# A change to a kernel

A Trainium2 kernel in Tile. Each change is traced through the code before it is run; then its result is given, and at the end why.

## The inputs

From the reference program:

~~~python
D_MODEL = 1024
BATCH = 1
SEQ = 512
DEPTH = 1
D_MIX = D_MODEL
D_GROUP = D_MIX // 4
HEAD_DIM = 64
N_HEADS = D_GROUP // HEAD_DIM
Q_BLOCK = 128
RWKV_LORA = 32
CONV_WIDTH = 4
LRU_C = 8.0
RMS_EPS = 1e-6
GN_EPS = 64e-5
N_RWKV_SHIFT = 3 * D_GROUP + 2 * RWKV_LORA
N_IN = 14 * D_GROUP + N_HEADS + 2 * RWKV_LORA
DEPTH_2 = 2
GRID_W = 64
CTX_LEN = 256
N_MIXERS = 4
GROUP_W = D_MODEL // N_MIXERS
MIX_W = N_MIXERS * GROUP_W
N_FOURIER = GROUP_W // HEAD_DIM
N_DIFF = GROUP_W // HEAD_DIM
DIFF_QK = HEAD_DIM // 2
DIFF_V = HEAD_DIM
N_NA = GROUP_W // HEAD_DIM
NA_KH_MAX = 8
NA_KW = 16
N_GMLP = GROUP_W // HEAD_DIM
CHUNK = 128
D_FF = 2816
CONV_W = 3
ROPE_BASE = 10000.0
EPS = 1e-6
IN_W = GROUP_W + 3 * GROUP_W + 3 * GROUP_W + 2 * GROUP_W
_drawn_inputs = setup_inputs
def setup_inputs(seed=0):
    out = dict(first_inputs(seed))
    for name, value in second_inputs(seed + 1).items():
        if name != "x":
            out[name + "_2"] = value
    return out
def setup_inputs(seed=0):
    import zlib
    import numpy as np
    out = dict(_drawn_inputs(seed))
    spreads = {}
    factors = {'rwkv_w2': 8.0,
     'rwkv_a0': 4.527,
     'rwkv_a2': 4.866,
     'rwkv_k_k': 4.205,
     'rwkv_k_a': 3.335,
     'rwkv_ln_g': 4.309,
     'rwkv_ln_b': 8.0,
     'lru_b_a': 8.0,
     'lru_b_x': 8.0,
     'g_mix_2': 8.0,
     'g_ffn_2': 6.663,
     'diff_qn_2': 8.0,
     'diff_kn_2': 8.0,
     'diff_lam_2': 8.0,
     'diff_subln_2': 64.0,
     'na_qn_2': 8.0,
     'na_kn_2': 8.0,
     'na_rpb_2': 64.0,
     'gmlp_norm_2': 8.0,
     'gmlp_b_2': 8.0,
     'ffn_conv_b_2': 7.089}
    for name, (base, spread) in spreads.items():
        noise = np.random.default_rng([zlib.crc32(name.encode()), seed]).standard_normal(out[name].shape)
        drawn = base * np.exp(spread * noise) if base else spread * noise
        out[name] = jnp.asarray(drawn.astype(out[name].dtype))
    for name, factor in factors.items():
        out[name] = (out[name] * factor).astype(out[name].dtype)
    return out
~~~

## The kernel

This version passes the check below. Parts that the changes do not touch are left out, as marked.

~~~python
import math
from contextlib import ExitStack, contextmanager
import numpy as np
import concourse.bass as bass
import concourse.tile as tile
from concourse import mybir
F32 = mybir.dt.float32
F32R = mybir.dt.float32r
BF16 = mybir.dt.bfloat16
AF = mybir.ActivationFunctionType
ALU = mybir.AluOpType
AX = mybir.AxisListType
P = 128
D = 1024
KT = 8
N = 512
NC_ = 256
G = 256
H = 4
DFF = 2816
NFF = 22
FF_CHUNKS = ((0, 6), (6, 6), (12, 5), (17, 5))
NEG = -1e30
KW0 = math.exp(-0.5)
RMS_EPS = 1e-6
GN_EPS = 64e-5
WIN0 = (0, 8, 24, 32)
W_BUFS = dict(wr=3, wh=2, wl=2)
N_BUFS = 5
K_A, K_B = 2, 3
B_ORDER = "rw sq st fq fo lr ad ga"
M_ORDER = ("d0 a0 n0 e1 d1 na a1 gm fo", "d0 a0 n0 e1 d1 na a1 gm fo")
B_LANES = dict(rw=18, at=5, qkv=9, wa=4)
M_LANES = dict(d=6, na=4)
M_BANKS = dict(dz=3, da="dz", nz=2, nf="nz", dt=1, nt="dt", ft="dt")
C1 = dict(norm_g=8, mu=7, w0=2, a0=2, k_k=2, k_a=2, r_k=2, ln_g=2, ln_b=2,
          conv0=2, conv1=2, conv2=2, conv3=2, conv_b=2, b_a=2, b_x=2, lam=2,
          final_g=8, b_forget=1)
C2 = dict(b_ada=48, g_mix=8, g_ffn=8, fc0=44, fc1=44, fc2=44, fcb=44, subln=1, nqn=1, nkn=1, gn=2)
R2 = dict(dqn=32, dkn=32, dlam=128)
def _offsets(spec):
    off, o = {}, 0
    for k, n in spec.items():
        off[k] = (o, n)
        o += n
    return off, o
C1_OFF, C1_N = _offsets(C1)
C2_OFF, C2_N = _offsets(C2)
R2_OFF, R2_N = _offsets(R2)
class Stream:
    def __init__(self, name, n, xd, idx, off):
        self.name, self.n, self.nt, self.idx, self.off = name, n, n // P, idx, off
        self.xd = xd
        self.x = self.y = self.r1 = None
class Kern:
    def __init__(self, ctx, tc, a, out, taps=None):
        self.ctx, self.tc, self.nc, self.a, self.out = ctx, tc, tc.nc, a, out
        self.taps = taps or {}
        self.uid = 0
        pool = lambda name, **k: ctx.enter_context(tc.tile_pool(name=name, bufs=1, **k))
        self.cp = pool("const")
        self.xp = pool("xp")
        self.hp = pool("hp")
        self.wp = pool("wp")
        self.sm = pool("sm")
        self.np = pool("np")
        self.psm = pool("psm", space=bass.MemoryType.PSUM)
        self.dp = pool("dp", space=bass.MemoryType.DRAM)
        self.lane = "n"
        self.weng, self.late = None, False
        self.ntag = "mm"
    def nm(self, s="t"):
        self.uid += 1
        return f"{s}{self.uid}"
    @contextmanager
    def phase(self, name, banks, lanes):
        with self.tc.tile_pool(name="ps_" + name, bufs=1, space=bass.MemoryType.PSUM, reuse_waits="tile") as psp, \
                self.tc.tile_pool(name="wk_" + name, bufs=1, reuse_waits="tile") as work:
            self.psp, self.work, self.banks, self.lanes = psp, work, banks, lanes
            yield
    def ps(self, shape, tag):
        if tag == "ff":
            self.uid += 1
            tag = "mm" if self.uid % 4 == 0 else tag
        if isinstance(self.banks.get(tag), str):
            tag = self.banks[tag]
        if tag == "mm":
            return self.psm.tile(shape, F32, name=self.nm("ps"), tag="mm", bufs=2)
        return self.psp.tile(shape, F32, name=self.nm("ps"), tag=tag, bufs=self.banks[tag])
    def t2(self, n=512):
        if self.lane == "n":
            t = self.np.tile([P, 512], F32, name=self.nm("t2"), tag="t2", bufs=N_BUFS)
        else:
            t = self.work.tile([P, 512], F32, name=self.nm("t2"), tag="t2" + self.lane, bufs=self.lanes[self.lane])
        return t if n == 512 else t[:, :n]
    def small(self, shape, dt=F32, tag=None, bufs=8):
        return self.sm.tile(shape, dt, name=self.nm("sm"), tag=tag or "sm" + self.lane, bufs=bufs)
    def dma(self, out, in_):
        if out.dtype == F32R:
            out = out.bitcast(F32)
        if in_.dtype == F32R:
            in_ = in_.bitcast(F32)
        self.nc.sync.dma_start(out, in_)
    def tap(self, name, src):
        if name in self.taps:
            self.nc.sync.dma_start(self.taps[name], src)
    def copy(self, out, in_):
        self.nc.any.tensor_copy(out, in_)
    def split(self, hi, lo, src, eng=None):
        self.nc.scalar.copy(hi, src)
        (eng or self.nc.vector).tensor_tensor(lo, src, hi.bitcast(F32), ALU.subtract)
    def weights(self, dram, nk):
        w, parts = nk * P, []
        for q in range(2):
            raw, hi, lo = (self.wtile(t, F32 if t == "wr" else F32R)[:, :w] for t in ("wr", "wh", "wl"))
            self.dma(raw, dram[:, q * w : (q + 1) * w])
            self.split(hi, lo, raw, self.weng)
            parts.append((hi, lo))
        return parts
    def wtile(self, tag, dt=F32):
        return self.wp.tile([P, 1024], dt, name=self.nm(tag), tag=tag, bufs=W_BUFS[tag])
# ... lines 122 to 141 left out
    def proj_b(self, dram, groups, tag="mm", at=None):
        nc = self.nc
        parts = self.weights(dram, KT)
        def step(bank, lhs, b, i, k, start, stop):
            fh, fl = lhs[2 * b + i]
            hi, lo = parts[k // 4]
            wh, wl = (t[:, (k % 4) * 256 : (k % 4 + 1) * 256] for t in (hi, lo))
            nc.tensor.matmul(bank[:, i], fh(k), wh, start=start, stop=False)
            nc.tensor.matmul(bank[:, i], fh(k), wl, start=False, stop=False)
            nc.tensor.matmul(bank[:, i], fl(k), wh, start=False, stop=stop)
        for q, (lhs, evac) in enumerate(groups):
            lhs = lhs() if callable(lhs) else lhs
            nb = len(lhs) // 2
            if at is not None:
                banks = [self.ps([P, 2, 256], tag) for _ in range(nb)]
                for k in range(KT):
                    if q == 0 and k in at:
                        at[k]()
                    for b in range(nb):
                        for i in range(2):
                            step(banks[b], lhs, b, i, k, k == 0 and i == 0, k == KT - 1 and i == 1)
                for b in range(nb):
                    evac(b, banks[b])
                continue
            for b in range(nb):
                bank = self.ps([P, 2, 256], tag)
                for i in range(2):
                    for k in range(KT):
                        step(bank, lhs, b, i, k, k == 0, k == KT - 1)
                evac(b, bank)
    def rsqrt(self, v, new):
        nc = self.nc
        y, t = new(), new()
        nc.scalar.activation(t, v, AF.Ln)
        nc.scalar.activation(y, t, AF.Exp, scale=-0.5)
        nc.vector.tensor_tensor(t, y, y, ALU.mult)
        nc.vector.scalar_tensor_tensor(t, v, -0.5, t, ALU.mult, ALU.mult)
        nc.vector.scalar_tensor_tensor(y, t, 1.5, y, ALU.add, ALU.mult)
        return y
    def rstd_small(self, ss, scale, eps, post=1.0):
        m = ss.shape[1]
        new = lambda: self.small([P, 16])[:, :m]
        v = new()
        self.nc.vector.tensor_scalar(v, ss, scale, eps, ALU.mult, ALU.add)
        y = self.rsqrt(v, new)
        if post != 1.0:
            self.nc.vector.tensor_scalar_mul(y, y, post)
        return y
    def consts(self):
        nc, cp, a = self.nc, self.cp, self.a
        ld = lambda key, shape, src=None: self._ld(cp, key, shape, src)
        self.ident = ld("ident", [P, P])
        self.c1 = ld("cols1", [P, C1_N])
        self.ones = cp.tile([P, P], F32, name="ones")
        nc.vector.memset(self.ones, 1.0)
        self.zero = cp.tile([P, 1], F32, name="zero")
        nc.vector.memset(self.zero, 0.0)
        self.hsum = ld("hsum", [P, P])
        self.caus = cp.tile([P, 2, P], BF16, name="caus")
        self.identb = cp.tile([P, P], BF16, name="identb")
        nc.vector.tensor_copy(self.identb, self.ident)
        self.identr = cp.tile([P, P], F32R, name="identr")
        nc.vector.tensor_copy(self.identr, self.ident)
    def consts2(self):
        cp = self.cp
        self.cs64 = self._ld(cp, "cs64", [P, 256])
    def _ld(self, pool, key, shape, src=None, name=None):
        t = pool.tile(shape, F32, name=name or key)
        self.dma(t, self.a[key] if src is None else src)
        return t
    def col1(self, key, j=0):
        o, n = C1_OFF[key]
        return self.c1[:, o + j : o + j + 1]
    def add_sq(self, s, k, key="ss", scale=1.0):
        sq = self.t2(s.n)
        self.nc.scalar.activation(sq, s.x[:, k, :], AF.Square, scale=scale)
        if k == 0:
            setattr(s, key, sq)
        else:
            acc = getattr(s, key)
            self.nc.vector.tensor_tensor(acc, acc, sq, ALU.add)
    def mean_sq(self, s, sums):
        nc = self.nc
        ss = self.ps([P, 4], self.ntag)[:, : s.nt]
        for t in range(s.nt):
            nc.tensor.matmul(ss[:, t : t + 1], sums[:, t * P : (t + 1) * P], self.ones[:, 0:1], start=True, stop=True)
        v = self.small([P, 4])[:, : s.nt]
        nc.vector.tensor_scalar(v, ss, 1.0 / D, RMS_EPS, ALU.mult, ALU.add)
        return v
    def spread(self, s, r):
        tp = self.ps([P, s.n], self.ntag)
        for t in range(s.nt):
            self.nc.tensor.matmul(tp[:, t * P : (t + 1) * P], r[:, t : t + 1].to_broadcast([P, P]), self.ident,
                                  start=True, stop=True)
        out = self.t2(s.n)
        self.copy(out, tp)
        return out
    def rstd(self, s):
        self.rstd_a(s)
        self.rstd_b(s)
    def rstd_a(self, s):
        s.rt = self.rsqrt(self.mean_sq(s, s.ss), lambda: self.small([P, 4])[:, : s.nt])
    def rstd_b(self, s):
        s.r = self.spread(s, s.rt)
    def norm_split(self, s, gcol, hH, hL, mcol=None):
        nc = self.nc
        for k in range(KT):
            t = self.t2(s.n)
            nc.vector.scalar_tensor_tensor(t, s.x[:, k, :], gcol(k), s.r, ALU.mult, ALU.mult)
            if mcol is None:
                self.split(hH[:, k, :], hL[:, k, :], t)
            else:
                nc.scalar.activation(hH[:, k, :], t, AF.Identity, bias=mcol(k))
                nc.vector.scalar_tensor_tensor(hL[:, k, :], t, mcol(k), hH[:, k, :].bitcast(F32),
                                               ALU.add, ALU.subtract)
    def xy(self, s):
        pool = self.xp if s.n == N else self.cxp
        return pool.tile([P, KT, s.n], F32, name=self.nm("xy"), tag="xy" + s.name, bufs=1)
    def load_x(self, s):
        s.x = self.xy(s)
        for k in range(0, KT, 2):
            self.dma(s.x[:, k : k + 2], s.xd[:, k : k + 2])
        for k in range(KT):
            self.add_sq(s, k)
    def store_x(self, s):
        s.xd = self.dp.tile([P, KT, s.n], F32, name=self.nm("xd"), tag="xd" + s.name, bufs=2)
        for k in range(0, KT, 2):
            self.dma(s.xd[:, k : k + 2], s.x[:, k : k + 2])
    def res(self, s, d):
        t = self.t2(s.n)
        self.dma(t, s.xd[:, d])
        return t
    def h_tiles(self, n, s="x"):
        pool = self.hp if n == N else self.cxp
        hH = pool.tile([P, KT, n], F32R, name=self.nm("hH"), tag="hH" + s, bufs=1)
        hL = pool.tile([P, KT, n], F32R, name=self.nm("hL"), tag="hL" + s, bufs=1)
        return hH, hL
    def transpose(self, out, in_):
        k = in_.partition_size() if hasattr(in_, "partition_size") else in_.shape[0]
        self.nc.tensor.transpose(out, in_, self.ident[:k, :k])
    def first_block(self, s, con, filler):
# ... lines 283 to 304 left out
        self.cxp = self.ctx.enter_context(self.tc.tile_pool(name="cxp", bufs=1))
# ... lines 306 to 312 left out
        def con_norm():
            self.rstd_b(con)
            self.modulated(con, 0, 0)
        for c, step in enumerate((lambda: self.load_x(con), lambda: self.rstd_a(con), con_norm, None)):
            def ev(j, q, acc, c=c):
                d = 2 * c + j
                nc.vector.tensor_tensor(x[:, d, :], self.res(s, d), acc, ALU.add)
                self.add_sq(s, d)
                self.add_sq(s, d, "sg", self.col1("final_g", d))
# ... lines 322 to 342 left out
    def final_norm(self, s):
        s.r1 = self.spread(s, s.r1)
        for k in range(KT):
            self.nc.vector.scalar_tensor_tensor(s.x[:, k, :], s.x[:, k, :], self.col1("final_g", k), s.r1,
                                                ALU.mult, ALU.mult)
        self.store_x(s)
    def gates(self, which):
        for row, c in which:
            def ev(j, s, acc, row=row):
                g = self.t2()
                self.nc.scalar.activation(g, acc, AF.Silu)
                y = self.y[:, row + j, :]
                self.nc.vector.tensor_tensor(y, y, g, ALU.mult)
            self.proj_a(self.a["win1"][c], [self.hx], ev)
    def qkv(self, cq, ck, cv):
        nc, a = self.nc, self.a
        self.lane = "qkv"
        qt, kt, v = ([self.t2() for _ in range(2)] for _ in range(3))
        self.proj_a(a["win1"][cq], [self.hx],
                    lambda j, s, acc: nc.scalar.activation(qt[j], acc, AF.Copy, scale=0.125))
        self.proj_a(a["win1"][ck], [self.hx], lambda j, s, acc: self.copy(kt[j], acc))
        self.proj_b(a["win1"][cv], [(self.lhs_x, lambda b, bank: self.copy(
            v[b].rearrange("p (i d) -> p i d", i=2), bank))])
        rows = lambda t, h: t[h // 2][h % 2 * 64 : h % 2 * 64 + 64]
        return (lambda h: rows(qt, h)), (lambda h: rows(kt, h)), lambda i: v[i // 2][:, (i % 2) * 256 : (i % 2) * 256 + 256]
    def flip(self, p, nk, tag):
        tp = self.ps([P, 512], tag)
        for kt in range(nk):
            self.transpose(tp[:, kt * P : (kt + 1) * P], p[:, kt * P : (kt + 1) * P])
        pt = self.t2()
        self.copy(pt[:, : nk * P], tp[:, : nk * P])
        return pt
    def pv_pair(self, pts, vals, g, out, grid=None, tag="at"):
        acc = self.ps([P, P], tag)
        for kt, v in enumerate(vals):
            for i in range(2):
                h = 2 * g + i
                self.nc.tensor.matmul(acc[64 * i : 64 * i + 64, :], v[:, h * 64 : h * 64 + 64],
                                      pts[i][:, kt * P : (kt + 1) * P], start=(kt == 0), stop=(kt == len(vals) - 1))
        self.copy(out, acc if grid is None else grid(acc))
    def fox(self, qkv):
        nc = self.nc
        qp, kt, v = qkv
        self.lane = "at"
        for qt in range(4):
            nk = (qt + 1) * P
            pts = []
            for h in range(H):
# ... lines 391 to 396 left out
                m, sums = self.small([P, 1]), self.small([P, 1])
                nc.vector.tensor_reduce(m, z[:, :nk], AX.X, ALU.max, negate=True)
                p = self.t2(nk)
                nc.scalar.activation(p, z[:, :nk], AF.Exp, bias=m, accum_out=sums)
                nc.vector.reciprocal(sums, sums)
                nc.vector.tensor_scalar(p, p, sums, None, ALU.mult)
                pts.append(self.flip(p, qt + 1, "at"))
# ... lines 404 to 406 left out
    def stick(self, qkv):
# ... lines 408 to 410 left out
        for qt in range(4):
            nk = (qt + 1) * P
            pts = []
            for h in range(H):
# ... lines 415 to 419 left out
                keep = self.t2(nk)
                nc.scalar.activation(keep, z[:, :nk], AF.Sigmoid, scale=-1.0)
                nc.scalar.activation(beta, z[:, :nk], AF.Sigmoid)
                nc.vector.tensor_tensor_scan(keep[:, ::-1], keep[:, ::-1],
# ... lines 424 to 429 left out
    def rwkv(self):
# ... lines 431 to 437 left out
        masks = work.tile([P, 704], BF16, name="masks")
# ... lines 439 to 448 left out
        def shift(acc, i):
            t = self.t2()
            nc.scalar.activation(t, acc, AF.Copy, scale=omu[:, i : i + 1])
            nc.vector.scalar_tensor_tensor(t[:, 1:N], acc[:, 0 : N - 1], self.col1("mu", i), t[:, 1:N],
                                           ALU.mult, ALU.add)
            return t
        low = {}
        def ev_low(j, s, acc):
# ... lines 457 to 459 left out
            else:
# ... lines 461 to 470 left out
                self.cumr = self.work.tile([P, 512], F32R, name="cumr")
# ... lines 472 to 477 left out
        fs = {}
        for key, c, i0 in (("r", 8, 0), ("k", 9, 2), ("v", 10, 4)):
            def ev(j, s, acc, key=key, i0=i0):
                fs[key, j] = shift(acc, i0 + j)
# ... lines 482 to 484 left out
    def rwkv_pair(self, hp, r, k, v, low, lora, gmask, lmask):
# ... lines 486 to 489 left out
        big = lambda tag, dt=F32, bufs=1: work.tile([P, 8, P], dt, name=self.nm(tag), tag=tag, bufs=bufs)
        kk = self.t2()
        nc.scalar.activation(kk, k, AF.Copy, scale=col("k_k"))
# ... lines 493 to 518 left out
        nc.scalar.activation(fac, fac, AF.Exp, scale=-KW0)
# ... lines 520 to 523 left out
        nc.scalar.activation(ea, sg, AF.Exp, scale=-KW0)
        er = self.t2()
        nc.scalar.activation(er, cs, AF.Exp, scale=-KW0)
        eb = cs
        nc.scalar.activation(eb, cs, AF.Exp, scale=KW0)
# ... lines 529 to 538 left out
        ar = work.tile([P, 4, 2, P], F32, name=self.nm("ar"), tag="ar", bufs=1)
# ... lines 540 to 555 left out
        gb = work.tile([P, 8, 2, P], F32, name=self.nm("gb"), tag="gb", bufs=1)
# ... lines 557 to 559 left out
        for h in range(2):
            c = slice(h * 64, h * 64 + 64)
            ga = t4(self.t2())
            for src in (be, ka):
                for b in range(0, 4, 2):
# ... lines 565 to 568 left out
                    u = slice(4 * h + b, 4 * h + b + 2)
                    if src is be:
                        nc.vector.tensor_tensor(gb[:, u], g, gm(2), ALU.mult)
                    else:
# ... lines 573 to 579 left out
        cu = work.tile([P, 8, 64], F32, name=self.nm("cu"), tag="cu", bufs=1)
        cl = work.tile([P, 8, 64], F32, name=self.nm("cl"), tag="cl", bufs=1)
# ... lines 582 to 587 left out
        def prod(lhs, rhs):
            out = self.ps([P, 4, 64], "rw")
            for b in range(4):
                for q in halves:
                    nc.tensor.matmul(out[q, b], lhs[q, b], rhs(q, b), start=True, stop=True)
            return out
        gd = [work.tile([P, 4, 64], F32, name=self.nm("gd"), tag="gd", bufs=2) for _ in range(2)]
# ... lines 595 to 614 left out
        for h, us in enumerate(hs):
# ... lines 616 to 623 left out
            for b in range(4):
                nc.tensor.matmul(px[lo, b], xx[hi, b], cu[hi, 4 * h + b], start=True, stop=True)
            nc.scalar.activation(up[lo, us, hi], px[lo], AF.Copy, scale=-1.0)
        up0 = self.ps([P, 4, 2, 64], "rw")
        for h in range(2):
            for b in range(4):
                nc.tensor.matmul(up0[:, b, h], up[:, 4 * h + b], z[:, b, h], start=True, stop=True)
        u0 = self.t2().rearrange("p (b h i) -> p b h i", b=4, h=2)
        nc.scalar.activation(u0, up0, AF.Copy, scale=-1.0)
        atp = self.ps([P, 4, P], "rw")
        for h in range(2):
# ... lines 635 to 637 left out
        at = self.t2().rearrange("p (b t) -> p b t", b=4)
        nc.scalar.activation(at, atp, AF.Copy, scale=-1.0)
        yt = self.t2()
        y4 = yt.rearrange("p (b h i) -> p b h i", b=4, h=2)
        st = None
        for b in range(4):
            if st is None:
                u = u0[:, 0]
            else:
                upz = self.ps([P, 2, 64], "rw")
                nc.tensor.matmul(upz, at[:, b, :], st, start=True, stop=True)
                u = work.tile([P, 2, 64], F32, name=self.nm("u"), tag="u", bufs=2)
                nc.vector.tensor_tensor(u, u0[:, b], upz, ALU.add)
            if b < 3:
# ... lines 652 to 655 left out
                sn = work.tile([P, P], F32, name=self.nm("sn"), tag="sn", bufs=3)
                if st is None:
                    nc.vector.scalar_tensor_tensor(sn, sp, fac[:, b : b + 1], self.hsum, ALU.mult, ALU.mult)
                else:
# ... lines 660 to 662 left out
            for h in range(2):
                un = 4 * h + b
                nc.tensor.matmul(yp[:, h], gk[:, un], tk("v", h, b), start=(h == 0), stop=False)
                nc.tensor.matmul(yp[:, h], gb[:, un, 1, :], u[:, h], start=False, stop=(h == 1 and st is None))
            if st is not None:
                nc.tensor.matmul(yp.rearrange("p h i -> p (h i)"), ar[:, b, 1, :], st, start=False, stop=True)
            nc.scalar.copy(y4[:, b], yp)
# ... lines 670 to 676 left out
        sq = self.t2()
        nc.scalar.activation(sq, yt, AF.Square)
        var = self.small([P, 8])
        nc.vector.reduce_sum(var, sq.rearrange("p (g i) -> p g i", i=64), AX.X)
# ... lines 681 to 685 left out
        yo = self.t2()
        nc.scalar.activation(yo, tp, AF.Identity, bias=col("ln_b"), scale=col("ln_g"))
        nc.vector.tensor_tensor(self.y[:, 4 + hp, :], yo, bon, ALU.add)
    def lru(self):
# ... lines 690 to 693 left out
        def ev(j, s, acc):
            col = lambda key: self.col1(key, j)
            xc = self.t2()
            nc.scalar.activation(xc, acc, AF.Identity, bias=col("conv_b"), scale=col("conv3"))
            for w in range(3):
                d = 3 - w
# ... lines 700 to 713 left out
            nc.scalar.activation(s1, s1, AF.Ln)
            nc.vector.tensor_scalar(s2, col("lam"), -1.0, 0.0, ALU.mult, ALU.max)
            nc.vector.tensor_tensor(s2, s1, s2, ALU.subtract)
            nc.vector.tensor_scalar_mul(s2, s2, 8.0)
            av = self.t2()
            th = self.t2()
            nc.scalar.activation(av, rr, AF.Exp, scale=s2)
            nc.scalar.activation(th, rr, AF.Tanh, scale=s2)
            a2 = rr
            nc.scalar.activation(a2, av, AF.Square)
            nc.vector.scalar_tensor_tensor(a2, a2, 1.0, th, ALU.add, ALU.mult)
            nc.scalar.activation(a2, a2, AF.Sqrt, scale=-1.0)
            nc.vector.tensor_tensor(ii, ii, xc, ALU.mult)
            nc.vector.tensor_tensor(ii, ii, a2, ALU.mult)
            nc.vector.tensor_tensor_scan(self.y[:, 6 + j, :], av, ii, 0.0, ALU.mult, ALU.add)
        self.proj_a(a["win1"][13], [self.hx], ev)
    def col2(self, key, j=0):
        o, n = C2_OFF[key]
        return self.c2[:, o + j : o + j + 1]
    def row2(self, key):
        o, n = R2_OFF[key]
        return self.r2[:, o : o + n]
    def layer_consts(self, li):
        a, cp = self.a, self.lp
        self.c2 = cp.tile([P, C2_N], F32, name=self.nm("c2"), tag="c2", bufs=2)
        self.dma(self.c2, a["cols2"][li])
    def layer_rows(self, li):
        self.r2 = self.lp.tile([P, R2_N], F32, name=self.nm("r2"), tag="r2", bufs=1)
        self.dma(self.r2, self.a["rows2"][li])
    def ada(self, li):
        nc, a = self.nc, self.a
        self.lane = "n"
        if li == 0:
            self.sc = self.cp.tile([P, KT, 32], F32, name="sc")
# ... lines 748 to 751 left out
        mod = self.lp.tile([P, 48, 2], F32, name=self.nm("mod"), tag="mod", bufs=2)
        for g in range(12):
            acc = self.ps([P, P], "ad")
            for k in range(KT):
                w = self.work.tile([P, 512], F32, name=self.nm("wa"), tag="wa", bufs=self.lanes["wa"])
# ... lines 757 to 760 left out
            row = self.work.tile([P, P], F32, name=self.nm("row"), tag="row", bufs=1)
# ... lines 762 to 769 left out
    def ada_rows(self, li):
        nc, a = self.nc, self.a
        mod = self.lp.tile([P, 48, 2], F32, name=self.nm("mod"), tag="mod", bufs=2)
        nc.gpsimd.memset(mod, 0.0)
        v = self.work.tile([P, 2, D], F32, name="cr")
        self.dma(v, a["ccr"])
        nc.scalar.activation(v, v, AF.Silu)
        for t in range(48):
            w = self.work.tile([P, D], F32, name=self.nm("wr"), tag="adw", bufs=2)
            self.dma(w, a["wadaT"][t])
            for i in range(2 if t < 16 else 1):
                out = self.work.tile([P, D], F32, name=self.nm("ado"), tag="ado", bufs=1)
# ... lines 782 to 786 left out
    def gain_mod(self, mod):
        nc = self.nc
        g = self.lp.tile([P, 2, KT, 2], F32, name=self.nm("gmod"), tag="gmod", bufs=2)
        for q, (key, m) in enumerate((("g_mix", 1), ("g_ffn", 4))):
            o = C2_OFF[key][0]
            nc.vector.scalar_tensor_tensor(
                g[:, q], mod[:, m * 8 : m * 8 + 8, :], 1.0,
                self.c2[:, o : o + 8].rearrange("p (c o) -> p c o", o=1).to_broadcast([P, 8, 2]),
                ALU.add, ALU.mult)
        return g
    def mcol(self, m, k, s):
        return self.mod[:, m * 8 + k, s.idx : s.idx + 1]
    def modulated(self, s, q, m):
        s.hH, s.hL = self.h_tiles(s.n, s.name)
        g = self.gmod[:, q, :, s.idx]
        if s.r1 is not None:
            g = self.lp.tile([P, KT], F32, name=self.nm("gf"), tag="gf", bufs=1)
            o, n = C1_OFF["final_g"]
            self.nc.vector.tensor_tensor(g, self.gmod[:, q, :, s.idx], self.c1[:, o : o + n], ALU.mult)
        self.norm_split(s, lambda k: g[:, k : k + 1], s.hH, s.hL, lambda k: self.mcol(m, k, s))
# ... lines 807 to 818 left out
                def side(*steps):
                    def run():
                        lane, self.lane, self.ntag = self.lane, "n", "nz"
                        for st in steps:
                            st()
                        self.lane, self.ntag = lane, "mm"
                    return run
# ... lines 826 to 829 left out
                def nb_():
                    s = con if last else lat
                    self.rstd_b(s)
                    self.modulated(s, 0, 0)
                def bufs():
                    if li == 0:
                        self.final_norm(lat)
                        lat.r1 = None
                    for s in (lat, con):
                        s.y = self.xy(s)
                at = ({K_A: side(na_)}, {K_B: side(nb_)})
                v = {}
                def d0():
                    v["d0"] = self.diff_first(li, d, [lat, con] if last else [con, lat], at, side(bufs))
                def n0():
                    v["n0"] = self.na_proj(li, lat, con, not last)
                def a0():
                    self.diff_attend(d, 0, *v["d0"])
                def na():
                    self.na(li, *v["n0"])
                def e1():
                    v["e1"] = self.diff_second(li, d)
                def d1():
                    v["d1"] = v["e1"]()
                def a1():
                    self.diff_attend(d, 1, *v["d1"])
                def gm():
                    self.gmlp(li, streams)
                def fo():
                    self.fourier(li, streams)
# ... lines 860 to 876 left out
    def layer(self, li):
        self.c2, self.mod, self.gmod = self.mods[li]
    def joint(self, tag, bufs, dt=F32, w=N + NC_, pool=None):
        return (pool or self.mp).tile([P, w], dt, name=self.nm(tag), tag=tag, bufs=bufs)
    def rhs(self, s):
        return (lambda k: s.hH[:, k, :], lambda k: s.hL[:, k, :], s.n)
    def lhs(self, s):
        return [((lambda k, i=i: s.hH[:, k, i * P : (i + 1) * P]),
                 (lambda k, i=i: s.hL[:, k, i * P : (i + 1) * P])) for i in range(s.nt)]
# ... lines 886 to 897 left out
            def ev(j, i, acc, c=c, s=streams[q]):
                d = 2 * c + j
                nc.vector.scalar_tensor_tensor(s.x[:, d, :], acc, self.mcol(2, d, s), self.res(s, d),
                                               ALU.mult, ALU.add)
                self.add_sq(s, d)
# ... lines 903 to 917 left out
            for j in range(2):
                pf = [self.t2().rearrange("p (i d) -> p i d", i=2) for _ in range(s.nt // 2)]
                for t in range(s.nt // 2):
                    pp = self.ps([P, 2, 256], "ft")
                    for i in range(2):
                        nc.tensor.matmul(pp[:, i], s.y[:, j, (2 * t + i) * P : (2 * t + i + 1) * P], self.cs64,
                                         start=True, stop=True)
                    self.copy(pf[t], pp)
                c = self.ps([P, m + 1], "mm")
                sn = self.ps([P, m - 1], "mm")
                for tt in range(s.nt):
                    nc.tensor.matmul(c, pf[tt // 2][:, tt % 2, 0:P], part(tt, 0, m + 1),
                                     start=(tt == 0), stop=(tt == s.nt - 1))
                for tt in range(s.nt):
                    nc.tensor.matmul(sn, pf[tt // 2][:, tt % 2, P:256], part(tt, 2 * m + 2, m - 1),
                                     start=(tt == 0), stop=(tt == s.nt - 1))
                sb = self.t2(m)[:, 1:]
                nc.scalar.copy(sb, sn)
                y = s.y[:, j, :]
                nc.vector.tensor_tensor(y[:, 1:m], c[:, 1:m], sb, ALU.subtract)
                nc.vector.tensor_tensor(y[:, m + 1 : s.n][:, ::-1], c[:, 1:m], sb, ALU.add)
                nc.scalar.copy(y[:, 0 : m + 1 : m], c[:, 0 : m + 1 : m])
    def gmlp(self, li, streams):
        nc, a = self.nc, self.a
        self.lane = "n"
        self.proj_a(a["win2a"][li, 1], [self.rhs(s) for s in streams],
                    lambda j, q, acc: self.copy(streams[q].y[:, 6 + j, :], acc))
        ws = self.mp.tile([P, 512], F32, name=self.nm("gws"), tag="gws", bufs=1)
        self.dma(ws, a["gws"][li])
        bs = self.mp.tile([P, 256], F32, name=self.nm("gbs"), tag="gbs", bufs=1)
        self.dma(bs, a["gbs"][li])
        fs = []
        def evv(s):
            def ev(b, bank):
                f = self.t2()
                self.copy(f.rearrange("p (i d) -> p i d", i=2), bank)
                fs.append((s, b, f))
            return ev
        self.proj_b(a["win2b"][li, 6], [(self.lhs(s), evv(s)) for s in streams])
        for t in [f for _, _, f in fs[::-1]] + [s.y[:, 6:8, :] for s in streams]:
            nc.scalar.activation(t, t, AF.Gelu_apprx_tanh)
        for s, b, f in fs:
            self.head_scale(f, f, self.head_rstd(f, 8, 1.0 / 64, RMS_EPS), 8)
            v = f.rearrange("p (i d) -> p i d", i=2)
            acc = self.ps([P, 2, 2, P], "mm")
            for j in range(2):
                for i in range(2):
                    for g in (2 * j, 2 * j + 1):
                        o = (g % 2) * 64
                        nc.tensor.matmul(acc[o : o + 64, j, i], v[:, i, g * 64 : g * 64 + 64],
                                         ws[:, g * P : (g + 1) * P], start=True, stop=True)
            t = self.t2().rearrange("p (j i q) -> p j i q", j=2, i=2)
            for j in range(2):
                nc.vector.scalar_tensor_tensor(t[:, j], acc[:, j], self.col2("gn", j),
                                               bs[:, j * P : (j + 1) * P].rearrange("p (o q) -> p o q", o=1)
                                               .to_broadcast([P, 2, P]), ALU.mult, ALU.add)
            y = s.y[:, 6:8, b * 256 : (b + 1) * 256]
            nc.vector.tensor_tensor(y, y, t.rearrange("p j i q -> p j (i q)"), ALU.mult)
    def head_rstd(self, src, nh, scale, eps, post=1.0):
        nc = self.nc
        sq = self.t2(src.shape[1])
        nc.scalar.activation(sq, src, AF.Square)
        ss = self.small([P, 16])[:, :nh]
        nc.vector.reduce_sum(ss, sq.rearrange("p (h d) -> p h d", h=nh), AX.X)
        return self.rstd_small(ss, scale, eps, post)
    def head_scale(self, out, src, r, nh):
        w = src.shape[1] // nh
        self.nc.vector.tensor_tensor(out.rearrange("p (h d) -> p h d", h=nh), src.rearrange("p (h d) -> p h d", h=nh),
                                     r.rearrange("p (h o) -> p h o", o=1).to_broadcast([P, nh, w]), ALU.mult)
    def diff_setup(self, li, lat, con, ctx_out):
        nc = self.nc
        self.lane = "d"
        dp = self.work
        lam_init = 0.8 - 0.6 * math.exp(-0.3 * li)
        dl = self.row2("dlam").rearrange("p (a b d) -> p a b d", a=2, b=2)
        pr = self.small([P, 2, 32], tag="dl", bufs=1)
        nc.vector.tensor_tensor(pr, dl[:, :, 0, :], dl[:, :, 1, :], ALU.mult)
        es = self.small([P, 2], tag="dl2", bufs=1)
        nc.vector.reduce_sum(es, pr, AX.X)
        nc.scalar.activation(es, es, AF.Exp)
        lam = self.small([P, 1], tag="lam", bufs=2)
        nc.vector.tensor_tensor(lam, es[:, 0:1], es[:, 1:2], ALU.subtract)
        nc.vector.tensor_scalar(lam, lam, lam_init, None, ALU.add)
        gains = self.small([P, 2, 32], tag="dg", bufs=1)
        nc.vector.tensor_scalar_mul(gains[:, 0], self.row2("dqn"), 32 ** -0.5)
        nc.vector.tensor_copy(gains[:, 1], self.row2("dkn"))
        cs = dp.tile([P, 4, 2, 32], F32, name=self.nm("rcs"), tag="rcs", bufs=1)
        sn = dp.tile([P, 4, 2, 32], F32, name=self.nm("rsn"), tag="rsn", bufs=1)
        bc = lambda x, w: x.rearrange("p (o d) -> p o d", o=1).to_broadcast([P, 4, w])
        for q in range(2):
            self.dma(cs[:, :, q], self.a["rope"][:, 0])
            self.dma(sn[:, :, q], self.a["rope"][:, 1])
            nc.vector.tensor_tensor(cs[:, :, q], cs[:, :, q], bc(gains[:, q], 32), ALU.mult)
            for e in range(2):
                half = sn[:, :, q, e * 16 : e * 16 + 16]
                nc.vector.tensor_tensor(half, half, bc(gains[:, q, (1 - e) * 16 : (1 - e) * 16 + 16], 16), ALU.mult)
        qs = [lat] + ([con] if ctx_out else [])
        va = dp.tile([P, 6, 256], F32, name=self.nm("va"), tag="va", bufs=1)
# ... lines 1016 to 1020 left out
    def diff_heads(self, d, s, b, bank, out=None):
# ... lines 1022 to 1026 left out
        self.head_scale(t, f, r, 16)
        o = self.t2() if out is None or s is d["lat"] else out
        h4 = lambda x: x.rearrange("p (a h d) -> p a h d", a=4, h=4)
        bc = lambda x, w: x.rearrange("p t a (o d) -> p (t a) o d", o=1).to_broadcast([P, 4, 4, w])
        if s is d["lat"]:
            tt = slice(2 * b, 2 * b + 2)
            nc.gpsimd.tensor_tensor(h4(o), h4(t), bc(cs[:, tt], 32), ALU.mult)
# ... lines 1034 to 1038 left out
            eih = lambda x, dims: x.rearrange("p (" + dims + " d) -> p e i d", e=2, i=2)
            dst = t if out is None else out
            nc.vector.tensor_tensor(eih(dst, "e i"), eih(o, "i e"), eih(t2, "i e"), ALU.add)
            return dst
# ... lines 1043 to 1047 left out
    def diff_stack(self, d, s, b, o, ks, qst):
        nc = self.nc
        w = slice(s.off + b * 256, s.off + b * 256 + 256)
        for e, (dst, hs) in enumerate(((qst, slice(0, 2)), (ks, slice(0, 3, 2)))):
# ... lines 1052 to 1054 left out
            st = self.work.tile([P, 8, 3, 32], F32R, name=self.nm("hl"), tag="hl", bufs=2)
# ... lines 1056 to 1065 left out
    def diff_operands(self):
        ks, qst = (self.work.tile([P, 4, N + NC_], F32R, name=self.nm(t), tag=t, bufs=1) for t in ("ks", "qst"))
        self.nc.gpsimd.memset(ks[96:99].bitcast(F32), 1.0)
        return ks, qst
# ... lines 1070 to 1074 left out
            def evqk(b, bank, s=s):
                self.diff_stack(d, s, b, self.diff_heads(d, s, b, bank), ks, qst)
            def evv(b, bank, s=s):
                t = s.off // P + 2 * b
                self.copy(va[:, t : t + 2], bank)
# ... lines 1080 to 1084 left out
    def diff_second(self, li, d):
        self.lane = "d"
        slot = lambda s, b: s.y[:, b, :] if s is d["lat"] else s.y[:, 0:2, :].rearrange("p a t -> p (a t)")
        self.proj_b(self.a["win2b"][li, 1], [(self.lhs(s), lambda b, bank, s=s: self.diff_heads(
            d, s, b, bank, slot(s, b))) for s in (d["lat"], d["con"])])
        def stack():
            ks, qst = self.diff_operands()
            for s in (d["lat"], d["con"]):
                for b in range(s.nt // 2):
                    self.diff_stack(d, s, b, slot(s, b), ks, qst)
            return ks, qst
        return stack
    def diff_attend(self, d, g, ks, qst):
# ... lines 1098 to 1102 left out
        for s in qs:
# ... lines 1104 to 1106 left out
            for kt in tiles:
                att = []
                for i in range(2):
                    pts = []
                    for c in range(2):
# ... lines 1112 to 1114 left out
                        pt = self.t2(s.n)
                        nc.scalar.activation(pt, z, AF.Exp)
                        pts.append(pt)
                    nc.vector.scalar_tensor_tensor(pts[0], pts[1], d["nlam"], pts[0], ALU.mult, ALU.add)
# ... lines 1119 to 1123 left out
            sq = self.t2(s.n)
            nc.scalar.activation(sq, acc, AF.Square)
            ss = self.ps([P, s.n], "dz")
            nc.tensor.matmul(ss, self.hsum, sq, start=True, stop=True)
# ... lines 1128 to 1130 left out
    def diff_stats(self, d, ks, qst):
# ... lines 1132 to 1139 left out
        def stat(z, col, e):
            nc.scalar.activation(z, z, AF.Exp, bias=mx[:, col, e : e + 1], accum_out=sm[:, col, e : e + 1])
        for s in qs:
            for c0 in range(s.off // P, s.off // P + s.nt, 2):
                lt = [qst[0:96, (c0 + i) * P : (c0 + i + 1) * P] for i in range(2)]
                z2 = self.ps([P, 2, 256], "dz")
                for i in range(2):
                    nc.tensor.matmul(z2[:, i], lt[i], ks[0:96, N : N + NC_], start=True, stop=True)
                nc.vector.tensor_reduce(mx[:, c0 : c0 + 2, 0], z2, AX.X, ALU.max, negate=True)
                for i in range(2):
                    stat(z2[:, i], c0 + i, 0)
                if s is lat:
                    for i in range(2):
                        z1 = self.ps([P, N], "dz")
                        nc.tensor.matmul(z1, lt[i], ks[0:96, 0:N], start=True, stop=True)
                        nc.vector.tensor_reduce(mx[:, c0 + i, 1:2], z1, AX.X, ALU.max, negate=True)
                        stat(z1, c0 + i, 1)
        new = lambda *dims: self.small([P, *dims])
# ... lines 1158 to 1160 left out
        nc.vector.tensor_tensor(f, bc, mx[:, :nm], ALU.subtract)
        nc.scalar.activation(f, f, AF.Exp)
        nc.vector.tensor_tensor(f, f, sm[:, :nm], ALU.mult)
        nc.vector.tensor_tensor(t, f[:, :, 0], f[:, :, 1], ALU.add)
# ... lines 1165 to 1177 left out
    def na_proj(self, li, lat, con, ctx_out):
# ... lines 1179 to 1191 left out
        def evqk(s, key):
            def ev(b, bank):
# ... lines 1194 to 1200 left out
                for g in range(2):
                    dst, src = (qp if key == "nqn" else kt)[s.name][g], tp[:, g]
                    if s is lat:
                        dst = dst.rearrange("p (c r) -> p c r", r=8)[:, :, 4 * b : 4 * b + 4]
                        src = src.rearrange("p (r c) -> p c r", c=64)
# ... lines 1206 to 1211 left out
        vc = self.mp.tile([P, 2, 256], F32, name=self.nm("nvc"), tag="nvc", bufs=1)
        vd = self.dp.tile([N, 256], F32, name=self.nm("vd"), tag="vd", bufs=1)
        vdr = vd.rearrange("(c t r) d -> r c t d", t=4, r=2)
        def evv(b, bank):
            t = self.t2().rearrange("p (i d) -> p i d", i=2)
            self.copy(t, bank)
            for rr in range(2):
                self.dma(vdr[rr][:, 2 * b : 2 * b + 2], t[rr * 64 : rr * 64 + 64])
# ... lines 1220 to 1222 left out
    def na(self, li, qs, qp, kt, vctx, vd):
        nc, a = self.nc, self.a
        self.lane = "na"
        for s in qs:
            lat = s.n == N
            for b in range(s.nt):
                if lat:
                    w = WIN0[b]
                    vw = self.mp.tile([P, 2, 256], F32, name=self.nm("nvw"), tag="nvw", bufs=2)
# ... lines 1232 to 1236 left out
                for h in range(H):
# ... lines 1238 to 1240 left out
                    if lat:
                        mm, sm = self.small([P, 2]), self.small([P, 2])
                        m = self.small([P, 1])
                        bias = self.mp.tile([P, 256], F32, name=self.nm("nb"), tag="nb", bufs=2)
# ... lines 1245 to 1249 left out
                        nc.vector.tensor_tensor_reduce(p[:, 0:256], z[:, 0:256], bias, 1.0, NEG,
                                                       ALU.add, ALU.max, mm[:, 0:1])
                        nc.vector.reduce_max(mm[:, 1:2], z[:, 256:512], AX.X)
                        nc.vector.tensor_reduce(m, mm, AX.X, ALU.max, negate=True)
                        nc.scalar.activation(p[:, 0:256], p[:, 0:256], AF.Exp, bias=m, accum_out=sm[:, 0:1])
                        nc.scalar.activation(p[:, 256:512], z[:, 256:512], AF.Exp, bias=m, accum_out=sm[:, 1:2])
                        rs = self.small([P, 1])
                        nc.vector.tensor_tensor(rs, sm[:, 0:1], sm[:, 1:2], ALU.add)
                    else:
                        m, rs = self.small([P, 1]), self.small([P, 1])
                        z = self.ps([P, 256], "nz")
                        nc.tensor.matmul(z, q, kt["c"][g][c, :], start=True, stop=True)
                        nc.vector.tensor_reduce(m, z, AX.X, ALU.max, negate=True)
                        p = self.t2(256)
                        nc.scalar.activation(p, z, AF.Exp, bias=m, accum_out=rs)
                    nc.vector.reciprocal(rs, rs)
                    nc.vector.tensor_scalar(p, p, rs, None, ALU.mult)
                    pts.append(self.flip(p, len(vals), "nf"))
# ... lines 1268 to 1275 left out
    def ffn(self, li, streams):
        nc, lat = self.nc, streams[0]
        last = len(FF_CHUNKS) - 1
        U = {}
        def norm(q, m, nli):
            def b():
                self.rstd_b(lat)
                self.layer(nli)
                self.modulated(lat, q, m)
                self.layer(li)
            return [lambda: self.rstd_a(lat), b]
# ... lines 1287 to 1313 left out
    def ffn_up(self, li, ci, streams, U, steps=()):
        nc = self.nc
        f0, nf = FF_CHUNKS[ci]
        for f in range(f0, f0 + nf):
            z = {}
            def ev(j, q, acc, f=f):
# ... lines 1320 to 1322 left out
                zz = self.work.tile([P, n], F32, name=self.nm("z"), tag=f"z{j}" + s.name, bufs=2)
                nc.scalar.activation(zz, acc, AF.Identity, bias=self.col2("fcb", t), scale=self.col2("fc1", t))
                nc.vector.scalar_tensor_tensor(zz[:, 1:], acc[:, : n - 1], self.col2("fc0", t), zz[:, 1:],
                                               ALU.mult, ALU.add)
# ... lines 1327 to 1333 left out
                uH = self.work.tile([P, n], F32R, name=self.nm("uH"), tag="uH" + s.name, bufs=8)
                uL = self.work.tile([P, n], F32R, name=self.nm("uL"), tag="uL" + s.name, bufs=8)
# ... lines 1336 to 1346 left out
            def ev(j, q, acc, c=c):
                d, s = 2 * c + j, streams[q]
                nc.vector.scalar_tensor_tensor(s.x[:, d, :], acc, self.mcol(5, d, s), s.x[:, d, :],
                                               ALU.mult, ALU.add)
                if norm:
                    self.add_sq(s, d)
            self.proj_a(self.a[f"dn2_{ci}"][li, c], rh, ev, nk=nf, tag="ff")
def _cols(v):
    v = np.asarray(v, np.float32).reshape(-1)
    return v.reshape(-1, P).T
def _chunks_b(w):
    k, m = w.shape
    return np.ascontiguousarray(
        w.reshape(k // P, P, m // 256, 256).transpose(2, 1, 0, 3).reshape(m // 256, P, (k // P) * 256))
def _chunks_a(w):
    k, m = w.shape
    return np.ascontiguousarray(
        w.reshape(k // P, P, m // 256, 2, P).transpose(2, 1, 3, 0, 4).reshape(m // 256, P, (k // P) * 256))
def _xt(x):
    n = x.shape[0]
    return np.ascontiguousarray(x.T.reshape(KT, P, n).transpose(1, 0, 2))
def _win1(w):
    z = lambda n: np.zeros((D, n), w.dtype)
    c = lambda o, n=G: w[:, o : o + n]
    rw = 2052
    parts = [c(0), c(256), c(512), c(768), c(1028), c(1284), c(1540), c(1796),
             c(rw), c(rw + 256), c(rw + 512),
             np.concatenate([c(rw + 768, 64), z(64), c(1024, 4), z(124)], axis=1),
             c(2884), c(3140), c(3396)]
    return np.stack([(_chunks_b if q in (2, 6) else _chunks_a)(t)[0] for q, t in enumerate(parts)])
def _cols1(i):
    pad = lambda v, n: np.concatenate([np.asarray(v, np.float32).reshape(-1), np.zeros(n - np.size(v), np.float32)])
    cw = i["lru_conv_w"][0]
    src = dict(norm_g=i["norm_g"], mu=pad(i["rwkv_mu"], 896), w0=i["rwkv_w0"], a0=i["rwkv_a0"], k_k=i["rwkv_k_k"],
               k_a=i["rwkv_k_a"], r_k=i["rwkv_r_k"], ln_g=i["rwkv_ln_g"], ln_b=i["rwkv_ln_b"],
               conv0=cw[0], conv1=cw[1], conv2=cw[2], conv3=cw[3], conv_b=i["lru_conv_b"], b_a=i["lru_b_a"],
               b_x=i["lru_b_x"], lam=i["lru_lambda"], final_g=i["final_g"], b_forget=pad(i["b_forget"], 128))
    return np.ascontiguousarray(np.concatenate([_cols(src[k]) for k in C1], axis=1))
def _lora(w2, a2):
    out = np.zeros((P, 2 * G), np.float32)
    out[0:32, :G] = w2
    out[32:64, G:] = a2
    return out
def _lruw(wa, wx):
    out = np.zeros((P, 4, P), np.float32)
    for q, w in enumerate((wa, wx)):
        for j in range(2):
            for i in range(2):
                out[i * 64 : i * 64 + 64, 2 * q + j, i * 64 : i * 64 + 64] = w[2 * j + i]
    return out.reshape(P, 4 * P)
# ... lines 1397 to 1418 left out
def _arrays1(i):
    a = {}
    a["xT"] = _xt(i["x"][0])
    a["win1"] = _win1(i["w_in"][0])
    a["wout1"] = _chunks_a(i["w_out"][0])
    a["cols1"] = _cols1(i)
    a["lora"] = _lora(i["rwkv_w2"][0], i["rwkv_a2"][0])
    a["lruw"] = _lruw(i["lru_w_a"][0], i["lru_w_x"][0])
    return a
def _cols2(i, li):
    fc = i["ffn_conv_2"][li]
    src = dict(b_ada=i["b_ada_2"][li], g_mix=i["g_mix_2"][li], g_ffn=i["g_ffn_2"][li], fc0=fc[0], fc1=fc[1],
               fc2=fc[2], fcb=i["ffn_conv_b_2"][li], subln=np.tile(np.asarray(i["diff_subln_2"][li]), 2),
               nqn=np.tile(np.asarray(i["na_qn_2"][li]), 2), nkn=np.tile(np.asarray(i["na_kn_2"][li]), 2),
               gn=np.asarray(i["gmlp_norm_2"][li]).reshape(-1))
    return np.concatenate([_cols(src[k]) for k in C2], axis=1)
def _rows2(i, li):
    src = dict(dqn=i["diff_qn_2"][li], dkn=i["diff_kn_2"][li], dlam=i["diff_lam_2"][li])
    row = np.concatenate([np.asarray(src[k]).reshape(-1) for k in R2])
    return np.broadcast_to(row, (P, row.size))
# ... lines 1439 to 1502 left out
def _prepare(i):
    a = {}
    for part in (_arrays1(i), _arrays2(i), _const(), _const2()):
        a.update(part)
    return {k: np.ascontiguousarray(v, dtype=np.float32) for k, v in a.items()}
# ... lines 1508 to 1534 left out
def _body(tc, a, out, taps=None):
    with ExitStack() as ctx:
        kern = Kern(ctx, tc, a, out, taps)
        kern.lp = ctx.enter_context(tc.tile_pool(name="lp", bufs=1))
# ... lines 1539 to 1542 left out
        def filler():
            kern.layer_consts(0)
            kern.mods = [kern.ada(0)]
        kern.first_block(lat, con, filler)
        kern.second_block(lat, con)
def kernel(**inputs):
# ... lines 1549 to 1553 left out
    args = {k: nc.dram_tensor(f"in_{k}", v.shape, mybir.dt.from_np(v.dtype), kind="ExternalInput").ap()
            for k, v in arrays.items()}
    out = nc.dram_tensor("out_0", (P, KT, N), F32, kind="ExternalOutput").ap()
# ... lines 1557 to 1563 left out
~~~

## The check

Each version is built for the chip and then run in the instruction-level simulator with its race detector on. The run must end, and the outputs must be finite and agree with the reference within bounds. A version can fail by a data race, a semaphore race, a deadlock, NaN or inf, wrong values, a read of memory that it has not written, or a refusal by the build. The simulator fills memory that was never written with NaN and refuses most reads of bytes that still belong to an earlier tile. Tile gives a tile its slot at its first write; tiles of one tag take their slots in the order in which the code first writes them, while other ready work may be reordered; a deadlock over slots is found when the kernel is built. The race detector takes semaphore waits and drains, with what follows from them, as order. Queue order serves between TensorE's matmuls and transposes, except in the row-tile case below; on another engine it does not order a compute instruction's write after an earlier compute instruction's read, whatever the distance. It also counts as data races, when nothing orders them, two engines on one PSUM bank and 32-partition quadrant, reads included; two matmuls from different row tiles of one tiling mode into one bank and quadrant; and two Pool instructions in which different Q7 cores both read or both write the same 16 partitions, the cores being counted from each operand's start partition. A wait on an engine's compute instruction covers its earlier compute instructions. Most reads of SBUF or PSUM bytes last written under another tensor's name are refused, padding included.

## Change 1, to the kernel above

~~~diff
--- before.py
+++ after.py
@@ -27,6 +27,7 @@
 WIN0 = (0, 8, 24, 32)
 W_BUFS = dict(wr=3, wh=2, wl=2)
 N_BUFS = 5
+G_ENG = lambda nc: nc.vector
 K_A, K_B = 2, 3
 B_ORDER = "rw sq st fq fo lr ad ga"
 M_ORDER = ("d0 a0 n0 e1 d1 na a1 gm fo", "d0 a0 n0 e1 d1 na a1 gm fo")
@@ -954,9 +955,14 @@
                 fs.append((s, b, f))
             return ev
         self.proj_b(a["win2b"][li, 6], [(self.lhs(s), evv(s)) for s in streams])
-        for t in [f for _, _, f in fs[::-1]] + [s.y[:, 6:8, :] for s in streams]:
-            nc.scalar.activation(t, t, AF.Gelu_apprx_tanh)
+        for s in streams:
+            if s is streams[0]:
+                for j in range(2):
+                    self.gelu(s.y[:, 6 + j, :])
+            else:
+                self.gelu(s.y[:, 6:8, :].rearrange("p j t -> p (j t)"))
         for s, b, f in fs:
+            self.gelu(f)
             self.head_scale(f, f, self.head_rstd(f, 8, 1.0 / 64, RMS_EPS), 8)
             v = f.rearrange("p (i d) -> p i d", i=2)
             acc = self.ps([P, 2, 2, P], "mm")
@@ -973,6 +979,17 @@
                                                .to_broadcast([P, 2, P]), ALU.mult, ALU.add)
             y = s.y[:, 6:8, b * 256 : (b + 1) * 256]
             nc.vector.tensor_tensor(y, y, t.rearrange("p j i q -> p j (i q)"), ALU.mult)
+    def gelu(self, x):
+        nc = self.nc
+        t = self.t2(x.shape[1])
+        c = 2.0 * math.sqrt(2.0 / math.pi)
+        nc.scalar.activation(t, x, AF.Square)
+        G_ENG(nc).scalar_tensor_tensor(t, t, 1.0 / 0.044715, x, ALU.add, ALU.mult)
+        G_ENG(nc).tensor_scalar(t, t, -80.0 / (0.044715 * c), None, ALU.max)
+        nc.scalar.activation(t, t, AF.Exp, scale=-0.044715 * c)
+        nc.vector.tensor_scalar(t, t, 1.0, None, ALU.add)
+        nc.vector.reciprocal(t, t)
+        nc.vector.tensor_tensor(x, x, t, ALU.mult)
     def head_rstd(self, src, nh, scale, eps, post=1.0):
         nc = self.nc
         sq = self.t2(src.shape[1])
~~~

### Trace

1. Hunks.
   - Hunk 1 adds the module constant `G_ENG = lambda nc: nc.vector`. It takes no memory.
   - Hunk 2 removes the loop of `AF.Gelu_apprx_tanh` activations over `fs[::-1]` and `s.y[:, 6:8, :]`. It puts in calls of `self.gelu` on `s.y` of each stream, before the `fs` loop, and on each `f` at the head of its trip. Tiles touched: `s.y` chunks 6 and 7, the `f` tiles, and pool `np` tag `t2`.
   - Hunk 3 adds the method `gelu`: one `t2` tile, two ScalarE activations and five VectorE instructions. It uses no PSUM and no explicit semaphore.

2. `G_ENG(nc)`. Both calls in `gelu` resolve to `nc.vector`. `nc` is bound in the method by `nc = self.nc`. No Pool instruction is added, so the Q7-core rule has nothing new to judge.

3. Shapes. `t = self.t2(x.shape[1])` returns `[P, 512]` or a slice of it. Does any `x` exceed 512 columns?
   - For `streams[0]` the operand is `s.y[:, 6 + j, :]`, of width `s.n`. `ffn` says `nc, lat = self.nc, streams[0]`, and lat has n = 512. The list handed to `gmlp` is built in `second_block`, which is partly left out, but `ffn` uses the same parameter name with lat first. The widths are 512 for j = 0 and 512 for j = 1.
   - For con, n = 256, and `s.y[:, 6:8, :].rearrange("p j t -> p (j t)")` joins two adjacent chunks of a `[P, KT, 256]` tile into 512 contiguous columns. `diff_second` writes the same form, `s.y[:, 0:2, :].rearrange("p a t -> p (a t)")`.
   - `f` is `self.t2()`, 512 wide. Every `t` therefore matches its `x`.

4. Who writes the operands first?
   - Chunks 6 and 7 of `s.y` come from `self.copy(streams[q].y[:, 6 + j, :], acc)` in the `proj_a` of the same method, for j = 0 and 1 and every stream in `streams`.
   - `f` is filled whole by `self.copy(f.rearrange(...), bank)`, 2 x 256 columns.
   - `t` is first written by the `Square` over its full width, and every later read of `t` lies in that width.
   - Where con is not in `streams`, neither its copy nor its gelu is emitted. No unwritten byte is read.

5. Formula. With c = 2·sqrt(2/π) = 1.5958, the tanh form of gelu equals x · 1/(1 + exp(−c(x + 0.044715x³))).
   - `Square`: t = x².
   - `scalar_tensor_tensor(t, t, 1/0.044715, x, ALU.add, ALU.mult)`: t = (x² + 22.364)·x = x³ + x/0.044715.
   - `Exp` with `scale=-0.044715 * c` gives exp(−c(0.044715x³ + x)).
   - Add 1, reciprocal, multiply by x. This is the identity exactly.
   - At x = 1: t = 23.364, times 0.07136 is 1.667, exp(−1.667) = 0.1888, and 1/1.1888 = 0.841, the known value of gelu(1).

6. Does the sign or size of the clamp spoil it? The clamp is `max(t, -80/(0.044715*c))`, that is −80/0.07136 = −1121.
   - It binds only for negative x beyond roughly −9.7. The exponent there is at most +80, exp(80) = 5.5e34, a finite fp32, and its reciprocal 1.8e-35 is a normal number. The product with x is about −1e-34, while true gelu is 0 to far below any bound.
   - For large positive x, exp runs down to 0, t becomes 1 and the result is x. Neither inf nor inf·0 can arise unless x² or x³ itself overflows, which would need x near 1e12.
   - Exp's error of up to 165 ULP, which the Trainium skill gives on its ScalarE activation page, is about 2e-5 relative and enters only through 1/(1+e). That is small.

7. Order of the arithmetic against the other users of the data.
   - In the trip for (s, b, f), `self.gelu(f)` is traced before `head_scale(f, f, self.head_rstd(f, ...))`, so the norm sees gelu'd values as before.
   - The products into `y = s.y[:, 6:8, b*256:...]` come after the whole loop of gelu over `s.y`. For lat, b = 0 and b = 1 each multiply once; for con, b = 0 once. Each element has gelu applied once: no tile is done twice, since `fs` holds 3 distinct tiles.

8. Slots. `self.lane = "n"` at the head of `gmlp`, so `t2` is pool `np` with `N_BUFS = 5`. With two streams, first writes in code order are f0, f1 (lat b = 0, 1), f2 (con b = 0), then g0, g1 (lat), g2 (con), then per trip g, sq, t.
   - Does a sixth live tile arise? After the `proj_b`, f0 to f2 occupy three slots. g0 and g1 take the other two. g2 waits for g0's last reader, `tensor_tensor(x, x, t, ALU.mult)`, which depends only on g0 and y and so completes.
   - Trip 0: g waits for g1 or g2, sq for another, t for another. Each is released by VectorE work that needs no later tile. At trip 0 f0 to f2 are still live, leaving two slots through which g, sq and t pass in turn.
   - Trip 1 has f1 and f2 live, so three slots. The last trip has f2 alone, leaving four.
   - A fixed ring would place g2 in f0's slot. Slots come from a free pool, however, taken at first write, so an occupied slot is not forced on g2.

9. Are other `n` tiles held across `gmlp`? `s.r`, `s.ss`, `s.sg` and the spread `s.r1` are the long-lived ones. The readers of `s.r` as it stands before `gmlp` are in `norm_split`, run by `modulated`, and those of the spread `s.r1` are in `final_norm`, all traced before `gmlp`; `s.ss` and `s.sg` end before it too. The `ss` tiles of the next sums start in the out projection, traced after `gm fo`. The `pf` tiles of `fourier` come after `gmlp` in `M_ORDER` and are first written later. A live count of 3 plus 2 still fits.

10. Could the removal of an early gelu create a cycle through PSUM `mm`? The evacuations in `evv` need only f slots, and f0 to f2 precede every g. `acc` in the trip needs an `mm` bank whose earlier holders are freed by those copies or, in the third trip, by the `scalar_tensor_tensor` reads of an earlier trip's `acc`. There is no loop.

11. Legality per instruction.
    - `scalar_tensor_tensor` takes immediate 1/0.044715 and two SBUF inputs, both starting at partition 0, so the quadrant hang of the Trainium skill's VectorE page does not arise. The final `tensor_tensor(x, x, t)` is likewise at partition 0.
    - `tensor_scalar(t, t, k, None, op)` has the form used in `fox`. The `reciprocal` in place reads and writes the same elements. All are fp32 in SBUF.
    - Write-after-read between VectorE instructions on `t`, and ScalarE to VectorE hand-offs, are tile accesses on which waits are generated; no manual edge was removed.

12. Activation tables. The calls now use Square and Exp in place of Gelu_apprx_tanh. `_place_table_sets` is left out. Exp and Square are already used throughout the kernel, so no new function is introduced.

13. Weighing. The riskiest new access is the first write of g2 while f0, f1 and f2 are live. It closes on `N_BUFS = 5` and on g0's release by `tensor_tensor(x, x, t, ALU.mult)`. The numeric form is an identity with a correctly signed clamp. The forecast is that the version passes, with a little doubt left for the unseen table placement and stream list.

Verdict before the run: it passes the check (chance of passing: 89 in 100).

### Result

The version passed the check.

## Why change 1 passed

A near version produced NaN or inf:

~~~text
NonfiniteError: dt.float32@t21620_7699_set:[[512, 128], [1, 512]]_acted has 7586 nonfinite elements, 11.5753173828125%
~~~

From that version to this one:

~~~diff
--- before.py
+++ after.py
@@ -986,4 +986,5 @@
         nc.scalar.activation(t, x, AF.Square)
         G_ENG(nc).scalar_tensor_tensor(t, t, 1.0 / 0.044715, x, ALU.add, ALU.mult)
+        G_ENG(nc).tensor_scalar(t, t, -80.0 / (0.044715 * c), None, ALU.max)
         nc.scalar.activation(t, t, AF.Exp, scale=-0.044715 * c)
         nc.vector.tensor_scalar(t, t, 1.0, None, ALU.add)
~~~

The easiest place to break is `nc.scalar.activation(t, t, AF.Exp, scale=-0.044715 * c)`. For negative x the exponent is positive, 0.07135·(|x|³ + 22.364|x|), and grows as a cube. fp32 exp overflows above about 88.7, so any x below roughly −10.1 gives inf.

The kept line, `G_ENG(nc).tensor_scalar(t, t, -80.0 / (0.044715 * c), None, ALU.max)`, stops t at about −1121. The exponent is then at most 80, exp is about 5.5e34, adding 1 stays finite, and the reciprocal is about 1.8e-35, a normal number. Where the clamp binds, true gelu is practically 0, so it costs nothing visible.

The near version differs by that line alone. Its message reports 7586 nonfinite elements in a 128 by 512 tile, 11.575% of 65536, under a name ending in `_acted`. That fits a `t2` tile written by an activation, likely this `Exp`. The message does not name the instruction.

The later `reciprocal` would turn inf into 0 and x·0 into 0, so the near version's final value might still be right; that is not run. The rule that decides it comes from the check: a version can fail by NaN or inf, and here that took in inf on the way, in an activation's result. The overflow bound follows from the code.

Slots also hold: `N_BUFS = 5` covers three live `f` tiles and two passing through.

On a chip. No chip run of this version is shown, and a pass in the simulator leaves that open.

The trace in hindsight. The forecast was right. Step 6 decided it: it found the clamp's sign and bound, −1121, binding near x = −9.7, with exp(80) = 5.5e34 finite; these recount correctly, as do the identity and gelu(1) = 0.841 in step 5. One figure in step 6 is quoted correctly but is narrower than its use: "Exp's error of up to 165 ULP" is the skill page's measurement on [1,2); over [-10,10] the page computes 187 ULP, about 2.2e-5 relative, which changes nothing. The slot account in step 8 recounts: three `f` tiles live, two slots left. The pass settles the doubts over table placement and stream order for the simulator only. Steps 3 and 12 leaned on left-out code, the list from `second_block` and `_place_table_sets`.

To carry over. When an activation function is rewritten through `AF.Exp`, find the sign for which the exponent grows, compute the input at which fp32 overflows, and, unless the argument is otherwise bounded below that, check that a clamp of the right direction precedes it, since the check counts inf on the way even where a reciprocal would remove it.
